# A change to a kernel

A Trainium2 kernel in raw Bass for eight cores. Each change is traced through the code before it is run; then its result is given, and at the end why.

## The inputs

From the reference program:

~~~python
D_MODEL = 2048
BATCH = 4
SEQ = 2048
DEPTH = 1
D_MIX = D_MODEL
ATTN_WIDTH = D_MIX // 2
GMLP_WIDTH = D_MIX - ATTN_WIDTH
ATTN_HEAD_DIM = 128
N_ATTN_HEADS = ATTN_WIDTH // ATTN_HEAD_DIM
DIFF_HALF = ATTN_HEAD_DIM // 2
ROPE_DIM = DIFF_HALF // 4
ROPE_THETA = 500000.0
N_GMLP_HEADS = 8
GMLP_HEAD_DIM = GMLP_WIDTH // N_GMLP_HEADS
CHUNK = 128
Q_BLOCK = 128
QK_WIDTH = N_ATTN_HEADS * 2 * DIFF_HALF
IN_WIDTH = 2 * QK_WIDTH + ATTN_WIDTH + 2 * GMLP_WIDTH
D_FF = 5632
CONV_WIDTH = 3
PLE_DIM = 256
EPS = 1e-6
kernel_name = "hybrid_diffattn_gmlp_convffn_encoder"
def setup_inputs(seed: int = 0) -> dict:
    key = jax.random.key(seed)
    ks = jax.random.split(key, 24)
    f32 = jnp.float32
    nrm = lambda k, shape, s: jax.random.normal(k, shape, f32) * s
    gain = lambda k, shape: 1.0 + 0.05 * jax.random.normal(k, shape, f32)
    L = DEPTH
    x = jax.random.normal(ks[0], (BATCH, SEQ, D_MODEL), f32)
    p = jax.random.normal(ks[1], (DEPTH, BATCH, SEQ, PLE_DIM), f32)
    positions = jnp.broadcast_to(jnp.arange(SEQ, dtype=jnp.int32), (BATCH, SEQ))
    return {
        "x": x,
        "p": p,
        "positions": positions,
        "g_mix": gain(ks[2], (L, D_MODEL)),
        "w_in": nrm(ks[3], (L, D_MODEL, IN_WIDTH), D_MODEL ** -0.5),
        "lambda_q1": nrm(ks[4], (L, DIFF_HALF), 0.1),
        "lambda_k1": nrm(ks[5], (L, DIFF_HALF), 0.1),
        "lambda_q2": nrm(ks[6], (L, DIFF_HALF), 0.1),
        "lambda_k2": nrm(ks[7], (L, DIFF_HALF), 0.1),
        "g_subln": gain(ks[8], (L, ATTN_HEAD_DIM)),
        "gmlp_ln_g": gain(ks[9], (L, GMLP_WIDTH)),
        "gmlp_ln_b": nrm(ks[10], (L, GMLP_WIDTH), 0.02),
        "w_spatial": nrm(ks[11], (L, N_GMLP_HEADS, CHUNK, CHUNK), CHUNK ** -0.5),
        "b_spatial": gain(ks[12], (L, N_GMLP_HEADS, CHUNK)),
        "w_out": nrm(ks[13], (L, D_MIX, D_MODEL), D_MIX ** -0.5),
        "g_ffn": gain(ks[14], (L, D_MODEL)),
        "w_up": nrm(ks[15], (L, D_MODEL, 2 * D_FF), D_MODEL ** -0.5),
        "conv_w": nrm(ks[16], (L, CONV_WIDTH, 2 * D_FF), CONV_WIDTH ** -0.5),
        "conv_b": nrm(ks[17], (L, 2 * D_FF), 0.02),
        "w_down": nrm(ks[18], (L, D_FF, D_MODEL), D_FF ** -0.5),
        "g_ple": gain(ks[19], (L, D_MODEL)),
        "w_ple_gate": nrm(ks[20], (L, D_MODEL, D_MODEL), D_MODEL ** -0.5),
        "w_ple_up": nrm(ks[21], (L, PLE_DIM, D_MODEL), PLE_DIM ** -0.5),
        "g_final": gain(ks[22], (D_MODEL,)),
    }
~~~

## The kernel

This version passes the check below. Parts that the changes do not touch are left out, as marked.

~~~python
import itertools
import math
import types
from contextlib import ExitStack
import numpy as np
import concourse.bass as bass
import concourse.mybir as mybir
from concourse.bass_utils import run_bass_kernel_spmd
F32 = mybir.dt.float32
BF16 = mybir.dt.bfloat16
I32 = mybir.dt.int32
AF = mybir.ActivationFunctionType
# ... lines 13 to 16 left out
NOWN = 1024
DFF = 5632
EPS = 1e-6
# ... lines 20 to 31 left out
class Reg:
    __slots__ = ("w", "r", "name")
    def __init__(self, name=""):
        self.w = None
        self.r = {}
        self.name = name
class DSem:
    def __init__(self, sem):
        self.sem = sem
        self.cnt = 0
class Eng:
    def __init__(self, name):
        self.name = name
        self.items = []
        self.sem = None
        self.cnt = 0
        self.seen = {}
        self.pending = False
        self.owned = set()
class Plan:
    def __init__(self, sems):
        self.pool = list(sems)
        self.E = {n: Eng(n) for n in ("pe", "act", "dve", "pool", "sp")}
        self.dsems = []
    def newsem(self):
        return self.pool.pop()
    def new_dsem(self):
        d = DSem(self.newsem())
        self.dsems.append(d)
        return d
    def _waits(self, e, reads, writes):
        deps = {}
        def add(tok):
            if tok is None:
                return
            sem, val = tok
            k = id(sem)
            if k in deps:
                if deps[k][1] < val:
                    deps[k] = (sem, val)
            else:
                deps[k] = (sem, val)
# ... lines 74 to 79 left out
        waits = []
        for k, (sem, val) in deps.items():
# ... lines 82 to 86 left out
            waits.append((sem, val))
# ... lines 88 to 97 left out
    def op(self, en, fn, reads=(), writes=(), inc=True):
        e = self.E[en]
        if e.sem is None or (e.cnt >= EPOCH and not e.pending):
            e.sem = self.newsem()
            e.owned.add(id(e.sem))
            e.cnt = 0
        waits = self._waits(e, reads, writes)
        tok = (e.sem, e.cnt + 1)
        e.items.append((waits, _freeze(fn), ("inc", e.sem) if inc else None))
        if inc:
            e.cnt += 1
            e.pending = False
        else:
            e.pending = True
        self._mark(tok, reads, writes)
    def dma(self, en, fn, dsem, reads=(), writes=(), after=()):
        e = self.E[en]
        waits = self._waits(e, reads, list(writes) + list(after))
        dsem.cnt += 16
        tok = (dsem.sem, dsem.cnt)
        e.items.append((waits, _freeze(fn), ("dma", dsem.sem)))
        self._mark(tok, reads, writes)
    def inherit(self, new, olds):
        for o in olds:
            for tok in ([o.w] if o.w else []) + list(o.r.values()):
                k = id(tok[0])
                if k not in new.r or new.r[k][1] < tok[1]:
                    new.r[k] = tok
    def barrier(self, engines=("pe", "act", "dve", "pool", "sp")):
        toks = []
        for n, e in self.E.items():
            assert not e.pending
            if e.sem is not None and e.cnt > 0:
                toks.append((e.sem, e.cnt))
        for d in self.dsems:
            if d.cnt > 0:
                toks.append((d.sem, d.cnt))
        for n in engines:
            e = self.E[n]
            waits = []
            for sem, val in toks:
                k = id(sem)
# ... lines 140 to 144 left out
                waits.append((sem, val))
            if waits:
                e.items.append((waits, None, None))
    def replay(self, en, eng):
        for waits, fn, post in self.E[en].items:
            for sem, val in waits:
                eng.wait_ge(sem, val)
# ... lines 152 to 157 left out
NB = 342
BLK = ((0, 342), (342, 342), (684, 342))
NT = 1026
def build_nc():
    nc = bass.Bass("TRN2", target_bir_lowering=False, dynamic_dma_scratch_size=4096)
    def din(name, shape, dt=F32):
        return nc.dram_tensor(name, list(shape), dt, kind="ExternalInput").ap()
    xo_d = din("xo", [2, 8, 128, 1024])
    xa_d = din("xa", [2, 8, 128, 1024])
    xh_d = din("xh", [2, 128, 1024])
# ... lines 168 to 187 left out
    y_d = nc.dram_tensor("y", [16, 128, NOWN], F32, kind="ExternalOutput").ap()
    TOTAL = 225000 // 4
    with ExitStack() as es:
        big = es.enter_context(nc.sbuf_tensor("big", [128, TOTAL], F32))
        ps = es.enter_context(nc.psum_tensor("ps", [128, 8, 512], F32))
        sems = [es.enter_context(nc.semaphore("s%d" % i)) for i in range(100)]
        P = Plan(sems)
        off = [0]
        def carve(nbytes):
            o = off[0]
            off[0] += (nbytes + 31) // 32 * 32
            assert off[0] <= TOTAL * 4, off[0]
            return o
        def V(o, dt, *dims):
            n = 1
            for d_ in dims:
                n *= d_
            assert o % 4 == 0
            if dt == F32 or dt == I32:
                ap = big[:, o // 4:o // 4 + n]
                if dt == I32:
                    ap = ap.bitcast(I32)
            else:
                ap = big[:, o // 4:o // 4 + (n + 1) // 2].bitcast(BF16)
                if n % 2:
                    ap = ap[:, 0:n]
            if len(dims) == 2:
                ap = ap.rearrange("p (a b) -> p a b", a=dims[0])
            elif len(dims) == 3:
                ap = ap.rearrange("p (a b c) -> p a b c", a=dims[0], b=dims[1])
            return ap
        Z1 = carve(36864)
        Z2 = carve(32768)
        Z3 = carve(32768)
        Z5 = carve(32768)
        Z4 = carve(16640)
        Z6 = carve(16640)
        NW = 6
        ZW = carve(NW * 4096)
        ZT = carve(2 * 4128)
        ZR = carve(4128)
        ZRO = carve(4128)
# ... lines 230 to 236 stand in the diff
        lams = V(carve(32), F32, 8)
        neglam = lams[:, 4:5]
        wsTb = V(carve(2048), BF16, 8, 128)
        cw = V(carve(1408), F32, 88, 4)
        rtok = V(carve(96), F32, 24)
        stat = V(carve(512), F32, 128)
        ZQ = carve(1376)
        invf = V(carve(32), F32, 8)[:, 0:1]
        xga = V(Z1, BF16, 16, 1152)
        xgb = V(Z2, BF16, 16, 1024)
        kT = V(Z3, BF16, 8, 2048)
        Vt = V(Z5, BF16, 16, 1024)
        qT = V(Z4, BF16, 8, 1040)
        mixA = qT
        uT = V(Z6, BF16, 8, 1040)
        mixG = uT
        XS = [V(Z4 + i * 4096, F32, 1024) for i in range(4)]
# ... lines 254 to 262 left out
        TO = [V(Z4 + i * 4096, F32, 1024) for i in range(2)]
        posi = V(Z4 + 8192, I32, NT)
        ang = V(Z4 + 12304, F32, NT)
        angk = V(Z6, F32, NT)
        angi = V(Z6 + 4128, I32, NT)
        gel = V(Z2, BF16, 9, 1024)
        biash = V(Z2 + 18432, F32, 8, 128)
        ut = [V(Z2 + 22528 + i * 4128, F32, 1032) for i in range(2)]
        to = Z5 + 16384
        lamv = V(to + 160, F32, 4, 64)
        lamt = V(to + 1184, F32, 2, 64)
        Pb = [V(o, BF16, 2, NB) for o in [ZT + i * 1368 for i in range(6)] + [ZS + 4104]]
        NP = len(Pb)
        XO = V(ZS, F32, 2, NB)
# ... lines 277 to 289 stand in the diff
        rffn = V(ZRO, F32, 1032)
        Rb = [Reg("bank%d" % i) for i in range(8)]
        R_c = Reg("const")
        st_i = [0]
        def stcol(n=1):
            i = st_i[0]
            if i + n > 128:
                i = 0
            st_i[0] = i + n
            return stat[:, i:i + n]
        def pe(out, lhsT, rhs, start, stop, reads, writes, inc):
            P.op("pe", lambda e: e.matmul(out, lhsT=lhsT, rhs=rhs, start=start, stop=stop), reads=reads, writes=writes, inc=inc)
        def act(out, in_, func, reads, writes, **kw):
            P.op("act", lambda e: e.activation(out=out, in_=in_, func=func, **kw), reads=reads, writes=writes)
        def tt(out, a, b, op, reads, writes, en="dve"):
            P.op(en, lambda e: e.tensor_tensor(out=out, in0=a, in1=b, op=op), reads=reads, writes=writes)
        def stt(out, a, sc, b, op0, op1, reads, writes):
            P.op("dve", lambda e: e.scalar_tensor_tensor(out=out, in0=a, scalar=sc, in1=b, op0=op0, op1=op1), reads=reads, writes=writes)
        def tsc(out, a, s1, s2, op0, op1, reads, writes, en="dve"):
            if s2 is None:
                P.op(en, lambda e: e.tensor_scalar(out=out, in0=a, scalar1=s1, scalar2=None, op0=op0), reads=reads, writes=writes)
            else:
                P.op(en, lambda e: e.tensor_scalar(out=out, in0=a, scalar1=s1, scalar2=s2, op0=op0, op1=op1), reads=reads, writes=writes)
        def cpy(out, a, reads, writes, en="dve"):
            P.op(en, lambda e: e.tensor_copy(out=out, in_=a), reads=reads, writes=writes)
        WU = []
# ... lines 316 to 320 left out
        for _ in range(3):
# ... lines 322 to 324 left out
        for n_ in GROUPS:
            gr.append((a0_, n_))
            a0_ += n_
        ffn_order = []
        for gi, (p0, npr) in enumerate(gr):
            ffn_order += [("up", gi, p) for p in range(p0 + (1 if gi else 0), p0 + npr)]
            if gi + 1 < len(gr):
                ffn_order.append(("up", gi + 1, gr[gi + 1][0]))
            ffn_order.append(("down", gi, 0))
        for kind, gi, p in ffn_order:
            if kind == "up":
                WU += [wup_d[p], wup_d[44 + p]]
            else:
                p0, npr = gr[gi]
# ... lines 339 to 346 stand in the diff
        wlive = []
        wnext = [0]
        wuse = [0]
        def pump(limit=1000, reads=()):
            while wfree and wnext[0] < min(limit, len(WU)):
                sl = wfree.pop(0)
                src = WU[wnext[0]]
                wnext[0] += 1
                dst = V(sl.o, BF16, 2048) if len(src.shape) == 2 else V(sl.o, BF16, src.shape[1], 128)
                P.dma("pool", lambda e: e.dma_start(out=dst, in_=src), sl.ds, reads=reads, writes=[sl.reg])
                wlive.append(sl)
        def take(n=1):
            got = wlive[wuse[0]:wuse[0] + n]
            assert len(got) == n
            wuse[0] += n
# ... lines 362 to 375 stand in the diff
            P.dma(en, lambda e: e.dma_start(out=dst, in_=src), P.new_dsem(), writes=[cr[nm]], after=after)
        cload("gcols", gcols, gcols_d)
        DS_x = [P.new_dsem() for _ in range(4)]
        x_i = [0]
        sq_i = [0]
        R_XS = [Reg() for _ in range(4)]
        R_SQ = [Reg() for _ in range(2)]
        R_ACC = [Reg(), Reg()]
        R_xgb = [[Reg() for _ in range(16)] for _ in range(2)]
        R_xga = [[Reg() for _ in range(16)] for _ in range(3)]
        x_q = []
        def x_issue(src):
# ... lines 388 to 390 left out
            P.dma("sp", lambda e: e.dma_start(out=XS[s], in_=src), DS_x[s], writes=[R_XS[s]])
            x_q.append(s)
# ... lines 393 to 408 left out
        def load_halo(a, i):
# ... lines 410 to 417 left out
            P.op("dve", lambda e: e.tensor_reduce(out=dst, in_=SQ[q].rearrange("p (k n) -> p n k", k=8), axis=AX.X, op=ALU.add),
                 reads=[R_SQ[q]], writes=[R_ACC[a]])
# ... lines 420 to 423 left out
        def lnexp(dst, R_dst):
            act(dst, dst, AF.Ln, [], [R_dst])
            act(dst, dst, AF.Exp, [], [R_dst], scale=-0.5)
        def rstd_bcast(acc, R_acc, n, dst, R_dst, b, scale=1.0 / D):
# ... lines 428 to 437 left out
        R_lam = Reg("lam")
# ... lines 439 to 446 left out
        def table_steps(which, n, tabs, rstd, R_r, R_t):
# ... lines 448 to 451 left out
            P.dma("sp", lambda e: e.dma_start(out=pi, in_=pos_d[which]), P.new_dsem(), writes=[cr["pos"]])
# ... lines 453 to 479 left out
        DS_k = [P.new_dsem() for _ in range(3)]
# ... lines 481 to 484 left out
        def move(st, R_st, ds, pieces, n, dstT, R_list, col, after):
            rg = Reg()
            for d0, hh, s0, m in pieces:
                P.dma("sp", lambda e: e.dma_start(out=dstT[d0:d0 + m, hh, col:col + n], in_=st[s0:s0 + m, 0:n]), ds,
                      reads=[R_st], after=after)
                R_list[hh].append(rg)
            rg.w = (ds.sem, ds.cnt)
# ... lines 492 to 528 left out
        R_roth = [Reg(), Reg()]
# ... lines 530 to 532 left out
        R_kT = [[[] for _ in range(8)] for _ in range(2)]
        R_qm = [[] for _ in range(8)]
        R_RT = [Reg() for _ in range(4)]
        R_KB = [Reg() for _ in range(6)]
        DS_kb = [P.new_dsem() for _ in range(6)]
        XB = [(xgb, R_xgb, 0, xrb, roth, R_roth, 1, 8), (xgb, R_xgb, 1, xrb, roth, R_roth, 1, 12),
# ... lines 539 to 544 left out
        def piece(blk, i):
            xg, R, bk = XB[blk][0:3]
# ... lines 547 to 550 left out
        def k_mm(t, blk, b):
            if t not in kslots:
                (kslots[t],) = take()
            xg, R, bk, xr = XB[blk][0:4]
            wt = V(kslots[t].o, BF16, 16, 128)
# ... lines 556 to 654 left out
        for _ in steps:
# ... lines 656 to 665 left out
        R_bias = Reg("bias")
        oldb = R_xgb[0] + R_xgb[1]
        P.inherit(R_bias, oldb)
        P.dma("sp", lambda e: e.dma_start(out=biash, in_=bsb_d), P.new_dsem(), writes=[R_bias])
# ... lines 670 to 672 left out
        R_gel = [Reg() for _ in range(9)]
        R_bn = Reg("bn")
# ... lines 675 to 690 left out
        R_ut = [Reg(), Reg()]
        for r in R_ut:
            P.inherit(r, oldb)
        R_u = [Reg() for _ in range(8)]
# ... lines 695 to 699 left out
        def gu_tile(t):
            (sl,) = take()
            wt = V(sl.o, BF16, 16, 128)
# ... lines 703 to 711 left out
        def spatial_bias():
            for i in range(2):
                pe(ps[:, 4 + i, :], onesb, wsTb[:, 4 * i:4 * i + 4, :].rearrange("p a b -> p (a b)"), True, True, [R_c, cr["wsT"]],
                   [Rb[4 + i]], True)
                for k in range(4):
                    hh = 4 * i + k
# ... lines 718 to 725 left out
        tsc(mr, bnmv[:, :, 1], EPS, None, ALU.add, None, [], [R_bn])
        lnexp(mr, R_bn)
        R_RQ = [R_ut[0], R_ut[1], Reg(), Reg()]
        vn_work = list(range(9))
        def vn_hook():
            for t in vn_work[:2]:
                P.op("dve", lambda e: e.tensor_scalar(out=gel[:, t, :], in0=gel[:, t, :], scalar1=bnmv[:, t, 0:1], scalar2=mr[:, t:t + 1],
                                                      op0=ALU.subtract, op1=ALU.mult), reads=[R_bn], writes=[R_gel[t]])
            del vn_work[:2]
        RQ = [ut[0], ut[1], V(ZRO + 640, F32, 342), V(ZRO + 640 + 1376, F32, 342)]
        for r in (R_RQ[2], R_RQ[3]):
# ... lines 737 to 748 stand in the diff
                pe(ps[:, b, k * 128:(k + 1) * 128], gel[:, t, hh * 128:(hh + 1) * 128], wsTb[:, hh, :], True, True,
                   [R_gel[t], cr["wsT"]], [Rb[b]], k == 3)
            stt(sx.rearrange("p (a b) -> p a b", a=4), ps[:, b, :].rearrange("p (a b) -> p a b", a=4), lncols[:, 0, hh:hh + 1],
# ... lines 752 to 759 stand in the diff
            (sl0[t],) = take()
            wt = V(sl0[t].o, BF16, 16, 128)
            bs = TB[t % 2]
            for bi, (x0, m) in enumerate(BLK):
                for kc in range(16):
                    pe(ps[:, bs[bi], 0:m], wt[:, kc, :], xga[:, kc, x0:x0 + m], kc == 0, kc == 15, [sl0[t].reg] + xra(x0, m, kc),
                       [Rb[bs[bi]]], kc == 15)
            release([sl0[t]])
        q_mm(0)
        q_mm(1)
        s1, s2 = kslot(), kslot()
        pa, ra = ps[:, 0:3, 0:NB], [Rb[0], Rb[1], Rb[2]]
        pb, rb = ps[:, 3:6, 0:NB], [Rb[3], Rb[4], Rb[5]]
        tt(b3(ut[0]), pa, b3(TC), ALU.mult, ra + R_tca, [R_ut[0]])
        tt(b3(ut[1]), pa, b3(TS), ALU.mult, ra + R_tca, [R_ut[1]])
        for bi, (x0, m) in enumerate(BLK):
            for which, (tab, base, s, op) in enumerate(((TS, 0, s1, ALU.subtract), (TC, 1, s2, ALU.add))):
                tmp, R_tmp = RQ[2 + which], R_RQ[2 + which]
                tt(tmp, ps[:, 3 + bi, 0:NB], tab[:, x0:x0 + m], ALU.mult, [Rb[3 + bi]] + R_tca, [R_tmp])
                if which == 0:
                    tt(KS[s][:, x0:x0 + m], ut[0][:, x0:x0 + m], tmp, ALU.subtract, [R_ut[0], R_tmp], [R_KS[s]])
                else:
                    tt(KS[s][:, x0:x0 + m], tmp, ut[1][:, x0:x0 + m], ALU.add, [R_ut[1], R_tmp], [R_KS[s]])
        move(KS[s1], R_KS[s1], DS_k[s1], rope_pieces(0), NT, qT, R_qm, 0, oldx)
        move(KS[s2], R_KS[s2], DS_k[s2], rope_pieces(1), NT, qT, R_qm, 0, oldx)
        for t in range(2, 8):
            q_mm(t)
            s = kslot()
            bs = TB[t % 2]
            tt(b3(KS[s]), ps[:, bs[0]:bs[0] + 3, 0:NB], b3(rown), ALU.mult, [Rb[i] for i in bs] + R_rown, [R_KS[s]])
            move(KS[s], R_KS[s], DS_k[s], rest_pieces(t - 2), NT, qT, R_qm, 0, oldx)
# ... lines 791 to 841 stand in the diff
            P.op("dve", lambda e: e.memset(qz[i], 0.0), writes=[R_qz[i]])
        def q_pad(u):
            b, hh = units[u]
            for c in range(2):
                cpy(qz[u % 2][64 * c:64 * c + 64, c, :], qT[64 * c:64 * c + 64, hh, b * NB:(b + 1) * NB], R_qm[hh] + [R_qb[hh][b]],
                    [R_qz[u % 2]])
        q_pad(0)
        def emit_qk(k):
            u, kt = k // 16, k % 16
            b, hh = units[u]
            s = k % 2
            rq = R_kT[0][hh] if kt < 8 else R_kT[1][hh]
            for c in range(2):
                pe(ps[:, 2 * s + c, 0:NB], kT[:, hh, kt * 128:(kt + 1) * 128], qz[u % 2][:, c, :], True, True,
                   (rq if kt in (0, 8) else []) + [R_qz[u % 2]], [Rb[2 * s + c]], c == 1)
            p = k % NP
            act(Pb[p], ps[:, 2 * s:2 * s + 2, 0:NB], AF.Exp, [Rb[2 * s], Rb[2 * s + 1]], [R_P[p]], scale=0.125)
        def emit_av(k):
            (b, hh), kt = units[k // 16], k % 16
            p = k % NP
            for c in range(2):
                pe(ps[:, 4 + c, 0:NB], Vt[:, kt, hh * 128:(hh + 1) * 128], Pb[p][:, c, :], kt == 0, kt == 15,
                   [R_P[p], R_V[kt][hh // 4]], [Rb[4 + c]], c == 1)
            if kt % 4 == 3:
                for w in range(8):
                    g = w % 4
                    pp = (k - 3 + w // 2) % NP
                    pe(ps[32 * g:32 * g + 32, 6, 0:NB], onesb[:, 0:32], Pb[pp][:, w % 2, :], kt == 3 and w < 4, kt == 15 and w >= 4,
# ... lines 870 to 876 stand in the diff
            cpy(S3[1], RS, [R_rs], [R_s3])
            tt(S3[2], RS, S3[1], ALU.subtract, [R_rs], [R_s3])
# ... lines 879 to 907 stand in the diff
                act(ha, hd, AF.Square, [R_h[j][b]], [R_hacc[b]])
            else:
                act(hsq, hd, AF.Square, [R_h[j][b]], [R_hsq])
                tt(ha, ha, hsq, ALU.add, [R_hsq], [R_hacc[b]])
        def wout_gen(b, ob, late=None):
            for j in range(16):
                (sl,) = take()
                wt = V(sl.o, BF16, 16, 128)
                bk = ob[j % len(ob)]
                for n_, kc in enumerate(list(range(8, 16)) + list(range(8))):
                    src = mixA if kc < 8 else mixG
                    rr = [R_qb[kc][b]] if kc < 8 else [R_u[kc - 8]]
                    pe(ps[:, bk, 0:NB], wt[:, kc, :], src[:, kc % 8, b * NB:(b + 1) * NB], n_ == 0, n_ == 15, [sl.reg] + rr, [Rb[bk]],
                       n_ == 15)
                    if n_ == 15:
                        release([sl])
                        hd = h[:, j, b * NB:(b + 1) * NB]
                        tt(hd, hd, ps[:, bk, 0:NB], ALU.add, [Rb[bk]], [R_h[j][b]])
                        if late is not None:
                            late(j, hd)
                        else:
                            later_sq.append(lambda b=b, j=j, hd=hd: add_sq(b, j, hd))
                    yield 1
        def fill(gen, n):
# ... lines 932 to 992 stand in the diff
            for b in range(3):
                acc, Ra = (hacc[:, b * NB:(b + 1) * NB], R_hacc[b]) if b < 2 else (hacc2, R_r1)
                bk = 6 + b % 2
                pe(ps[:, bk, 0:NB], onesf, acc, True, True, [Ra, R_c], [Rb[bk]], True)
                tsc(rffn[:, b * NB:(b + 1) * NB], ps[:, bk, 0:NB], 1.0 / D, EPS, ALU.mult, ALU.add, [Rb[bk]], [R_rf])
            lnexp(rffn[:, 0:NT], R_rf)
        R_hf = [Reg(), Reg()]
        R_ta = [Reg(), Reg()]
        R_sg = [Reg(), Reg()]
        R_act = [Reg() for _ in range(31)]
        actb = [V(o, BF16, 1024) for o in ACT_O]
        for r in R_hf:
            P.inherit(r, R_P)
        P.inherit(R_ta[0], [R_rm, R_r0, R_r1])
# ... lines 1007 to 1013 stand in the diff
            P.op("pool", lambda e: e.memset(hf[i][:, 0:1], 0.0), writes=[R_hf[i]])
        first_tile = [True]
        def up_pair(p):
            slot = p % 31
            for sel in range(2):
                (sl,) = take()
                wt = V(sl.o, BF16, 16, 128)
                blk = sel * 44 + p
                s = f_i[0] % 2
                f_i[0] += 1
                bs = TB[s]
                for bi, (x0, m) in enumerate(BLK):
                    for kc in range(16):
                        pe(ps[:, bs[bi], 0:m], wt[:, kc, :], hg[:, kc, x0:x0 + m], kc == 0, kc == 15, [sl.reg, R_hg[kc]], [Rb[bs[bi]]],
                           kc == 15)
                release([sl])
                if first_tile[0]:
                    first_tile[0] = False
                    ffn_rstd()
                    P.inherit(R_sg[1], R_hacc)
                tt(hf[s][:, 1:1 + NT].rearrange("p (a b) -> p a b", a=3), ps[:, bs[0]:bs[0] + 3, 0:NB], b3(rffn), ALU.mult,
                   [Rb[i] for i in bs] + [R_rf], [R_hf[s]])
                act(ta[s], hf[s][:, 1:1025], AF.Identity, [R_hf[s], cr["cw"]], [R_ta[s]], scale=cw[:, blk, 1:2], bias=cw[:, blk, 3:4])
                stt(ta[s], hf[s][:, 0:1024], cw[:, blk, 0:1], ta[s], ALU.mult, ALU.add, [R_hf[s], cr["cw"]], [R_ta[s]])
                stt(ta[s], hf[s][:, 2:1026], cw[:, blk, 2:3], ta[s], ALU.mult, ALU.add, [R_hf[s], cr["cw"]], [R_ta[s]])
                if sel == 0:
                    act(sgb[p % 2], ta[s], AF.Silu, [R_ta[s]], [R_sg[p % 2]])
                else:
# ... lines 1042 to 1048 stand in the diff
        def h2(j):
            return h[:, j, 0:1024].rearrange("p (a b) -> p a b", a=2)
        def sumsq(j):
            hd = h[:, j, 0:1024]
            if j == 0:
                act(hac3, hd, AF.Square, [R_h[j][0]], [R_ta[0]])
            else:
                act(sq2[j % 2], hd, AF.Square, [R_h[j][0]], [R_hf[j % 2]])
                tt(hac3, hac3, sq2[j % 2], ALU.add, [R_hf[j % 2]], [R_ta[0]])
        def down(gi, last):
            p0, npr = gr[gi]
            if last:
                for r in R_xp:
                    P.inherit(r, R_hg)
            for j in range(16):
                (sl,) = take()
                wt = V(sl.o, BF16, npr, 128)
# ... lines 1066 to 1078 left out
        wpu = V(Z4 + 4096, BF16, 2, 2048)
        done_dn = [0]
        ups_after = [0]
        for kind, gi, p in ffn_order:
            if kind == "up":
                up_pair(p)
                if done_dn[0] == 2:
                    ups_after[0] += 1
                    if ups_after[0] == 4:
                        cload("pT", pTb, pT_d, "pool", after=R_act[15:31])
                        cload("wpu", wpu, wpu_d, "pool", after=R_act[15:31])
            else:
                down(gi, gi == len(gr) - 1)
                done_dn[0] += 1
        gt = [V(Z4 + 12288 + i * 2048, F32, 512) for i in range(4)]
        R_gt = [Reg() for _ in range(4)]
# ... lines 1095 to 1101 stand in the diff
            sl = Slot(Z4 + 20480 + i * 4096)
            P.inherit(sl.reg, R_act[15:31])
            wfree.append(sl)
        pump()
        wgs = take(16)
        def blk_rstd(bk, b):
            c0 = bk * 512
            pe(ps[:, b, :], onesf, hac3[:, c0:c0 + 512], True, True, [R_hc[bk], R_c], [Rb[b]], True)
            tsc(rffn[:, c0:c0 + 512], ps[:, b, :], 1.0 / D, EPS, ALU.mult, ALU.add, [Rb[b]], [R_rb[bk]])
            lnexp(rffn[:, c0:c0 + 512], R_rb[bk])
# ... lines 1112 to 1115 left out
        for bk in range(2):
# ... lines 1117 to 1125 left out
        def final(bk, j, en):
            c0 = bk * 512
            hd = h[:, j, c0:c0 + 512]
            tt(hd, hd, rffn[:, c0:c0 + 512], ALU.mult, [R_rb[bk]], [R_hb[bk][j]], en)
            P.dma("sp", lambda e: e.dma_start(out=y_d[j, :, c0:c0 + 512], in_=hd), DS_y[j % 4], reads=[R_hb[bk][j]])
        DS_y = [P.new_dsem() for _ in range(4)]
# ... lines 1132 to 1141 left out
        def emit_b(bk, j, s, pb_):
            c0 = bk * 512
            hd = h[:, j, c0:c0 + 512]
# ... lines 1145 to 1158 left out
        for bk in range(2):
            c0 = bk * 512
            for j in range(16):
                wt = V(wgs[j].o, BF16, 16, 128)
# ... lines 1163 to 1186 left out
        for n_, e_ in P.E.items():
# ... lines 1188 to 1205 left out
def make_in_maps(inp):
# ... lines 1207 to 1215 left out
    gcols = ca(np.stack([cols(sq("g_mix")), cols(sq("g_ffn")), cols(sq("g_ple")), cols(np.asarray(inp["g_final"], np.float32))], axis=1))
    lncols = ca(np.stack([cols(sq("gmlp_ln_g")), cols(sq("gmlp_ln_b"))], axis=1))
# ... lines 1218 to 1274 left out
~~~

## The check

Each version is built for the chip and then run in the instruction-level simulator with its race detector on. The run must end, and the outputs must be finite and agree with the reference within bounds. A version can fail by a data race, a semaphore race, a deadlock, NaN or inf, wrong values, a read of memory that it has not written, or a refusal by the build. The simulator fills memory that was never written with NaN and refuses most reads of bytes that still belong to an earlier tile.

## Change 1, to the kernel above

~~~diff
--- before.py
+++ after.py
@@ -230,7 +230,6 @@
         ZS = carve(3 * 2080)
         onesf = V(carve(512), F32, 128)
         onesb = V(carve(256), BF16, 128)
-        selw = [V(carve(256), BF16, 128) for _ in range(2)]
         gcols = V(carve(256), F32, 4, 16)
         lncols = V(carve(64), F32, 2, 8)
         gsubc = V(carve(32), F32, 8)[:, 0:1]
@@ -277,13 +276,14 @@
         OO = V(ZS + 2736, F32, NB)
         qz = [V(o, BF16, 2, NB) for o in (ZRO + 2052, carve(1376))]
         R0, R1, RM = [V(ZR + i * 1368, F32, NB) for i in range(3)]
+        LA = V(ZR, F32, 2, NB)
         S3 = [V(ZRO + i * 684, BF16, NB) for i in range(3)]
         RS = RM
         hsq = V(ZQ, F32, NB)
         h = V(Z1, F32, 16, NT)
         ZE = Z1 + 65664
-        hg = V(Z3, BF16, 16, NT)
-        ACT_O = [Z3 + 32832 + i * 2048 for i in range(15)] + [Z4 + i * 2048 for i in range(16)]
+        hg = V(Z5 - 64, BF16, 16, NT)
+        ACT_O = [Z3 + i * 2048 for i in range(15)] + [Z4 + i * 2048 for i in range(16)]
         hf = [V(ZT + i * 4128, F32, 1032) for i in range(2)]
         ta = [V(ZR, F32, 1024), V(ZS, F32, 1024)]
         sgb = [V(ZS + 4096, BF16, 1024), V(ZE, BF16, 1024)]
@@ -339,8 +339,9 @@
                 WU += [wdn_d[j, :, p0:p0 + npr, :] for j in range(16)]
         WU += [wg_d[t] for t in range(16)]
         class Slot:
-            def __init__(self, o):
+            def __init__(self, o, once=False):
                 self.o = o
+                self.once = once
                 self.reg = Reg("w")
                 self.ds = P.new_dsem()
         wfree = [Slot(ZW + i * 4096) for i in range(NW)]
@@ -362,14 +363,11 @@
             return got
         def release(sls):
             for sl in sls:
-                wfree.append(sl)
+                if not sl.once:
+                    wfree.append(sl)
             pump()
         P.op("dve", lambda e: e.memset(onesf, 1.0), writes=[R_c])
         P.op("dve", lambda e: e.memset(onesb, 1.0), writes=[R_c])
-        P.op("dve", lambda e: e.memset(selw[0], 0.0), writes=[R_c])
-        P.op("dve", lambda e: e.memset(selw[1], 0.0), writes=[R_c])
-        for g in range(4):
-            P.op("dve", lambda e: e.memset(selw[g % 2][32 * g:32 * g + 32, :], 1.0 / 32), writes=[R_c])
         cr = {}
         def cload(nm, dst, src, en="sp", after=()):
             cr[nm] = Reg(nm)
@@ -737,12 +735,10 @@
             P.inherit(r, R_roth)
         R_qb = [[Reg() for _ in range(3)] for _ in range(8)]
         sp_i = [0]
-        def spatial():
-            if sp_i[0] >= 16:
-                return
+        def spatial_mm():
             grp, hh = sp_i[0] // 8, sp_i[0] % 8
-            b = (6, 7)[sp_i[0] % 2]
-            sx, R_sx = SPT[sp_i[0] % 2], R_SPT[sp_i[0] % 2]
+            b = 7
+            sx, R_sx = SPT[sp_i[0] % 2], R_ut[sp_i[0] % 2]
             sp_i[0] += 1
             for k in range(4):
                 t = 4 * grp + k
@@ -752,8 +748,7 @@
                 biash[:, hh, :].unsqueeze(1).broadcast_to([128, 4, 128]), ALU.mult, ALU.add, [Rb[b], R_bias, cr["lncols"]], [R_sx])
             dst = mixG[:, hh, grp * 512:(grp + 1) * 512]
             tt(dst, dst, sx, ALU.mult, [R_sx], [R_u[hh]])
-        SPT = [V(ZRO, F32, 512), V(ZRO + 2048, F32, 512)]
-        R_SPT = [Reg(), Reg()]
+        SPT = [ut[0][:, 0:512], ut[1][:, 0:512]]
         sl0 = {}
         oldx = R_XS + [R_tco, R_ang]
         def q_mm(t):
@@ -791,51 +786,57 @@
             if t == 2:
                 while vn_work:
                     vn_hook()
-                for r in R_SPT:
-                    P.inherit(r, [R_bn] + R_RQ[2:] + R_roth)
-            else:
-                for _ in range(3):
-                    spatial()
-        while sp_i[0] < 16:
-            spatial()
-        for hh in range(8):
-            pe(ps[:, 6, 2 * hh:2 * hh + 2], gel[:, 8, hh * 128:(hh + 1) * 128], wsTb[:, hh, 0:2], True, True, [R_gel[8], cr["wsT"]], [Rb[6]],
-               hh == 7)
-        hx = ut[0][:, 0:16].rearrange("p (a b) -> p a b", a=8)
-        tt(hx, ps[:, 6, 0:16].rearrange("p (a b) -> p a b", a=8), lncols[:, 0, :].unsqueeze(2).broadcast_to([128, 8, 2]), ALU.mult,
-           [Rb[6], cr["lncols"]], [R_ut[0]])
-        tt(hx, hx, biash[:, :, 0:2], ALU.add, [R_bias], [R_ut[0]])
-        tt(mixG[:, :, 1024:1026], mixG[:, :, 1024:1026], hx, ALU.mult, [R_ut[0]], R_u)
+        def spatial_halo():
+            for hh in range(8):
+                pe(ps[:, 7, 2 * hh:2 * hh + 2], gel[:, 8, hh * 128:(hh + 1) * 128], wsTb[:, hh, 0:2], True, True, [R_gel[8], cr["wsT"]], [Rb[7]],
+                   hh == 7)
+            hx = ut[0][:, 0:16].rearrange("p (a b) -> p a b", a=8)
+            tt(hx, ps[:, 7, 0:16].rearrange("p (a b) -> p a b", a=8), lncols[:, 0, :].unsqueeze(2).broadcast_to([128, 8, 2]), ALU.mult,
+               [Rb[7], cr["lncols"]], [R_ut[0]])
+            tt(hx, hx, biash[:, :, 0:2], ALU.add, [R_bias], [R_ut[0]])
+            tt(mixG[:, :, 1024:1026], mixG[:, :, 1024:1026], hx, ALU.mult, [R_ut[0]], R_u)
         R_h = [[Reg() for _ in range(3)] for _ in range(16)]
-        DS_h = [P.new_dsem() for _ in range(4)]
         oldh = R_xga[0] + R_xga[1] + R_xga[2] + oldb + R_gel + R_ut + [R_bias]
-        for bk in range(2):
-            for i in range(8):
-                src = xa_d[bk, i].rearrange("p (a b) -> p a b", a=2)
-                P.dma("sp", lambda e: e.dma_start(out=h[:, 2 * i:2 * i + 2, bk * 512:(bk + 1) * 512], in_=src), DS_h[bk], after=oldh)
-        for i in range(2):
-            src = xh_d[i].rearrange("p (a b) -> p a b", a=8)[:, :, 0:2]
-            P.dma("sp", lambda e: e.dma_start(out=h[:, 8 * i:8 * i + 8, 1024:1026], in_=src), DS_h[2], after=oldh)
-        for j in range(16):
-            R_h[j][0].w = (DS_h[0].sem, DS_h[0].cnt)
-            R_h[j][1].r = {0: (DS_h[0].sem, DS_h[0].cnt), 1: (DS_h[1].sem, DS_h[1].cnt)}
-            R_h[j][2].r = {1: (DS_h[1].sem, DS_h[1].cnt), 2: (DS_h[2].sem, DS_h[2].cnt)}
+        DS_h = [P.new_dsem() for _ in range(8)]
+        DS_hh = P.new_dsem()
+        src_h = [[xa_d[bk, i].rearrange("p (a b) -> p a b", a=2) for i in range(8)] for bk in range(2)]
+        def h_first(i, gate):
+            P.dma("sp", lambda e: e.dma_start(out=h[:, 2 * i:2 * i + 2, 0:512], in_=src_h[0][i]), DS_h[i], reads=gate, after=oldh)
+            P.dma("sp", lambda e: e.dma_start(out=h[:, 2 * i:2 * i + 2, 512:684], in_=src_h[1][i][:, :, 0:172]), DS_h[i], after=oldh)
+            for j in (2 * i, 2 * i + 1):
+                for b in range(2):
+                    R_h[j][b].w = (DS_h[i].sem, DS_h[i].cnt)
+        def h_last(i, gate, after=()):
+            P.dma("sp", lambda e: e.dma_start(out=h[:, 2 * i:2 * i + 2, 684:1024], in_=src_h[1][i][:, :, 172:512]), DS_h[i],
+                  reads=gate + [R_h[2 * i][0]], after=list(after) + oldh)
+            for j in (2 * i, 2 * i + 1):
+                R_h[j][2].w = (DS_h[i].sem, DS_h[i].cnt)
+        def h_tail(after):
+            for i in range(2):
+                src = xh_d[i].rearrange("p (a b) -> p a b", a=8)[:, :, 0:2]
+                P.dma("sp", lambda e: e.dma_start(out=h[:, 8 * i:8 * i + 8, 1024:1026], in_=src), DS_hh, after=list(after) + oldh)
+            for j in range(16):
+                R_h[j][2].r = {0: (DS_hh.sem, DS_hh.cnt)}
+        SM = h[:, 0, 684:1026]
+        LB = [h[:, 1, 684:1026], h[:, 2, 684:1026]]
+        R_sm, R_la, R_lb, R_yb = Reg(), Reg(), Reg(), Reg()
+        DS_l = P.new_dsem()
+        for r in (R_sm, R_lb):
+            P.inherit(r, oldh)
         R_P = [Reg() for _ in range(NP)]
         for r in R_P:
             P.inherit(r, R_tca + R_KS)
         R_XO, R_oo, R_qz = Reg(), Reg(), [Reg(), Reg()]
         for r in [R_XO, R_oo]:
             P.inherit(r, R_KS)
-        R_s3, R_r0, R_r1, R_rm, R_hsq = [Reg() for _ in range(5)]
+        R_s3, R_rm, R_hsq = [Reg() for _ in range(3)]
         R_rs = R_rm
-        for r in (R_r0, R_r1, R_rm):
+        for r in (R_la, R_rm):
             P.inherit(r, R_rown)
         for r in [R_s3] + R_qz:
-            P.inherit(r, [R_bn] + R_roth + R_RQ[2:] + R_SPT)
+            P.inherit(r, [R_bn] + R_roth + R_RQ[2:])
         hacc = V(ZE, F32, 684)
         R_hacc = [Reg(), Reg()]
-        for r in R_hacc:
-            P.inherit(r, oldh)
         units = [(b, hh) for b in range(3) for hh in range(8)]
         LAG = 2
         for i in range(2):
@@ -870,7 +871,13 @@
                        [R_P[pp], R_c], [Rb[6]], w == 7)
             if kt == 15:
                 cpy(XO, ps[:, 4:6, 0:NB], [Rb[4], Rb[5]], [R_XO])
-                split3(ps[:, 6, 0:NB], [Rb[6]])
+                cpy(SM, ps[:, 6, 0:NB], [Rb[6]], [R_sm])
+                yb = y_d[0, 4 * (k // 16 % 2):4 * (k // 16 % 2) + 4, 0:NB]
+                P.dma("sp", lambda e: e.dma_start(out=yb, in_=h[0:128:32, 0, 684:1026]), DS_l, reads=[R_sm], writes=[R_yb])
+                P.dma("sp", lambda e: e.dma_start(out=LA, in_=yb[0:2, :].partition_broadcast(128)), DS_l, reads=[R_yb], writes=[R_la])
+                P.dma("sp", lambda e: e.dma_start(out=h[:, 1:3, 684:1026], in_=yb[2:4, :].partition_broadcast(128)), DS_l, reads=[R_yb],
+                      writes=[R_lb])
+                R_la.w = R_lb.w = (DS_l.sem, DS_l.cnt)
         def split3(src, rr):
             cpy(S3[0], src, rr, [R_s3])
             tt(RS, src, S3[0], ALU.subtract, rr + [R_s3], [R_rs])
@@ -879,29 +886,35 @@
         def sum3(w):
             for i in range(3):
                 pe(ps[:, 7, 0:NB], w, S3[i], i == 0, i == 2, [R_s3, R_c], [Rb[7]], i == 2)
-        def post_a(u, c):
-            R, Rr = ((R0, R_r0), (R1, R_r1))[c]
-            sum3(selw[c])
-            act(R, ps[:, 7, 0:NB], AF.Ln, [Rb[7]], [Rr])
-            act(R, R, AF.Exp, [], [Rr], scale=-1.0)
-            if c == 0:
-                tt(OO, XO[:, 0, :], R, ALU.mult, [R_XO, Rr], [R_oo])
-            else:
-                stt(R, XO[:, 1, :], neglam, R, ALU.mult, ALU.mult, [R_XO, R_lam], [Rr])
-                tt(OO, OO, R, ALU.add, [Rr], [R_oo])
-                tt(RM, OO, OO, ALU.mult, [R_oo], [R_rm])
-                split3(RM, [R_rm])
+        def post_add(u):
+            for c in range(2):
+                tt(LA[:, c, :], LA[:, c, :], LB[c], ALU.add, [R_lb], [R_la])
+        def post_ln(u):
+            act(LA, LA, AF.Ln, [], [R_la])
+        def post_exp(u):
+            act(LA, LA, AF.Exp, [], [R_la], scale=-1.0)
+        def post_o(u):
+            tt(OO, XO[:, 0, :], LA[:, 0, :], ALU.mult, [R_XO, R_la], [R_oo])
+            stt(LA[:, 1, :], XO[:, 1, :], neglam, LA[:, 1, :], ALU.mult, ALU.mult, [R_XO, R_lam], [R_la])
+            tt(OO, OO, LA[:, 1, :], ALU.add, [R_la], [R_oo])
+            tt(RM, OO, OO, ALU.mult, [R_oo], [R_rm])
+            split3(RM, [R_rm])
         def post_b(u):
             sum3(onesb)
-            tsc(R0, ps[:, 7, 0:NB], 1.0 / 128, EPS, ALU.mult, ALU.add, [Rb[7]], [R_r0])
-        def post_c(u):
+            tsc(RM, ps[:, 7, 0:NB], 1.0 / 128, EPS, ALU.mult, ALU.add, [Rb[7]], [R_rm])
+        def post_rs(u, i):
+            if i == 0:
+                act(RM, RM, AF.Ln, [], [R_rm])
+            else:
+                act(RM, RM, AF.Exp, [], [R_rm], scale=-0.5)
+        def post_out(u):
             b, hh = units[u]
-            lnexp(R0, R_r0)
-            stt(mixA[:, hh, b * NB:(b + 1) * NB], OO, gsubc, R0, ALU.mult, ALU.mult, [R_oo, R_r0, R_lam], [R_qb[hh][b]])
+            stt(mixA[:, hh, b * NB:(b + 1) * NB], OO, gsubc, RM, ALU.mult, ALU.mult, [R_oo, R_rm, R_lam], [R_qb[hh][b]])
         later_sq = []
-        def flush_sq():
-            while later_sq:
+        def flush_sq(n=100):
+            while later_sq and n > 0:
                 later_sq.pop(0)()
+                n -= 1
         def add_sq(b, j, hd):
             ha = hacc[:, b * NB:(b + 1) * NB]
             if j == 0:
@@ -932,61 +945,135 @@
             for _ in range(n):
                 if next(gen, None) is None:
                     break
+        sp_done = [False]
+        wonce = []
         gen = itertools.chain(wout_gen(0, [7]), wout_gen(1, [7]))
+        FILL = [0, 0, 3, 2, 2, 2, 2, 2, 3, 2, 2, 2, 2, 3, 3, 2]
         nstep = 16 * 24
         for k in range(nstep + LAG):
+            u, st = k // 16, k % 16
+            if u == 23 and st == 0:
+                for i in range(7):
+                    sl = Slot(Z3 + i * 4096, True)
+                    P.inherit(sl.reg, R_kT[0][i] + R_kT[1][i])
+                    wfree.append(sl)
+                    wonce.append(sl.reg)
+                pump()
             if k < nstep:
                 emit_qk(k)
-            u, st = k // 16, k % 16
-            fl = 9 <= u < 24 and st in (1, 2, 3, 4, 9, 10, 11, 12)
-            if fl:
-                fill(gen, 2)
+            nf = FILL[st] if 9 <= u < 24 else 0
+            fill(gen, nf - nf // 2)
+            if u < 9 and st in (3, 8, 12):
+                if sp_i[0] < 16:
+                    spatial_mm()
+                elif not sp_done[0]:
+                    spatial_halo()
+                    sp_done[0] = True
+                    for r in R_hacc:
+                        P.inherit(r, R_ut)
             ka = k - LAG
+            if u >= 2 and st == 1:
+                post_b(u - 2)
             if ka >= 0 and ka % 16 != 0:
                 if ka % 16 == 1:
                     emit_av(ka - 1)
                 emit_av(ka)
-            if fl:
-                fill(gen, 2)
+            fill(gen, nf // 2)
+            if u >= 24:
+                continue
             if u < 23 and st == 9:
                 q_pad(u + 1)
-            if st in (7, 15):
-                flush_sq()
-            if u < 24:
-                if u >= 1 and st == 6:
-                    post_a(u - 1, 0)
-                if u >= 1 and st == 8:
-                    post_a(u - 1, 1)
-                if u >= 1 and st == 14:
-                    post_b(u - 1)
-                if u >= 2 and st == 0:
-                    post_c(u - 2)
-        post_c(22)
-        post_a(23, 0)
-        fill(gen, 16)
-        post_a(23, 1)
-        fill(gen, 16)
-        post_b(23)
-        post_c(23)
-        fill(gen, 1000)
-        flush_sq()
+            if st in (12, 14):
+                flush_sq(1)
+            gate = [R_P[k % NP]]
+            if st == 6:
+                if 1 <= u <= 4:
+                    h_first(u - 1, gate)
+                elif 7 <= u <= 8:
+                    h_first(2 * u - 10, gate)
+                    h_first(2 * u - 9, gate)
+                elif 10 <= u < 16:
+                    h_last(u - 8, gate)
+            if u >= 1:
+                if st == 8:
+                    post_add(u - 1)
+                if st == 10:
+                    post_ln(u - 1)
+                if st == 11:
+                    post_exp(u - 1)
+                if st == 11:
+                    post_o(u - 1)
+            if u >= 2:
+                if st == 3:
+                    post_rs(u - 2, 0)
+                if st == 4:
+                    post_rs(u - 2, 1)
+                if st == 5:
+                    post_out(u - 2)
         oldk = [r for l in (R_kT[0] + R_kT[1]) for r in l] + [r for l in R_V for r in l]
         R_hg = [Reg() for _ in range(16)]
         for r in R_hg:
             P.inherit(r, oldk)
-        hacc2 = R1
-        hq = [RM, R0]
+        hacc2 = LA[:, 1, :]
+        hq = [RM, LA[:, 0, :]]
+        R_r0, R_r1 = Reg(), Reg()
         R_hq = [R_rm, R_r0]
+        def hg_copy(j):
+            act(hg[:, j, 0:2 * NB], h[:, j, 0:2 * NB], AF.Copy, [R_h[j][0], R_h[j][1], cr["gcols"]], [R_hg[j]], scale=gcols[:, 1, j:j + 1])
         def late(j, hd):
-            act(hg[:, j, 0:2 * NB], h[:, j, 0:2 * NB], AF.Copy, [R_h[j][0], R_h[j][1], cr["gcols"]], [R_hg[j]], scale=gcols[:, 1, j:j + 1])
             if j == 0:
                 act(hacc2, hd, AF.Square, [R_h[j][2]], [R_r1])
             else:
                 act(hq[j % 2], hd, AF.Square, [R_h[j][2]], [R_hq[j % 2]])
                 tt(hacc2, hacc2, hq[j % 2], ALU.add, [R_hq[j % 2]], [R_r1])
             act(hg[:, j, 2 * NB:NT], hd, AF.Copy, [R_h[j][2], cr["gcols"]], [R_hg[j]], scale=gcols[:, 1, j:j + 1])
-        for _ in wout_gen(2, [0, 1, 2, 3, 4, 5], late):
-            pass
+        lsl = {}
+        def wl(j, n0, n1):
+            if n0 == 0:
+                (lsl[j],) = take()
+            sl = lsl[j]
+            wt = V(sl.o, BF16, 16, 128)
+            bk = j % 6
+            for n_ in range(n0, n1):
+                kc = (n_ + 8) % 16
+                src = mixA if kc < 8 else mixG
+                rr = [R_qb[kc][2]] if kc < 8 else [R_u[kc - 8]]
+                pe(ps[:, bk, 0:NB], wt[:, kc, :], src[:, kc % 8, 2 * NB:NT], n_ == 0, n_ == 15, [sl.reg] + rr, [Rb[bk]], n_ in (14, 15))
+            if n1 == 16:
+                release([sl])
+                hd = h[:, j, 2 * NB:NT]
+                tt(hd, hd, ps[:, bk, 0:NB], ALU.add, [Rb[bk]], [R_h[j][2]])
+                late(j, hd)
+        post_rs(22, 0)
+        post_rs(22, 1)
+        post_out(22)
+        fill(gen, 1000)
+        post_add(23)
+        for i in range(2):
+            h_last(i, [], [R_sm, R_lb])
+        h_tail([R_sm, R_lb])
+        post_ln(23)
+        post_exp(23)
+        post_o(23)
+        flush_sq()
+        for j in range(8):
+            hg_copy(j)
+        for j in range(4):
+            wl(j, 0, 15)
+        post_b(23)
+        post_rs(23, 0)
+        post_rs(23, 1)
+        post_out(23)
+        for r in (R_r0, R_r1):
+            P.inherit(r, [R_la])
+        for j in range(8, 16):
+            hg_copy(j)
+        for j in range(4, 6):
+            wl(j, 0, 15)
+        for j in range(6):
+            wl(j, 15, 16)
+        for j in range(6, 16):
+            wl(j, 0, 16)
         R_rf = Reg("rffn")
         def ffn_rstd():
             P.inherit(R_rf, [R_s3] + R_qz)
@@ -1007,7 +1094,7 @@
         P.inherit(R_ta[1], [R_XO, R_oo] + R_P)
         P.inherit(R_sg[0], [R_XO, R_oo] + R_P)
         for i in range(31):
-            P.inherit(R_act[i], oldk if i < 15 else [r for l in R_qb for r in l] + [r for l in R_qm for r in l] + R_u)
+            P.inherit(R_act[i], oldk + wonce if i < 15 else [r for l in R_qb for r in l] + [r for l in R_qm for r in l] + R_u)
         f_i = [0]
         dn_i = [0]
         for i in range(2):
@@ -1042,7 +1129,7 @@
                     tt(actb[slot], ta[s], sgb[p % 2], ALU.mult, [R_ta[s], R_sg[p % 2]], [R_act[slot]])
         PB = [(6, 7), (0, 1), (2, 3), (4, 5)]
         R_xp = [Reg() for _ in range(16)]
-        xp = V(Z3, BF16, 16, 1024)
+        xp = V(Z5, BF16, 16, 1024)
         sqb = hf
         sq2 = [V(ZT, F32, 1024), V(ZT + 4128, F32, 1024)]
         hac3 = ta[0]
@@ -1095,7 +1182,7 @@
         for r in R_gt:
             P.inherit(r, R_act[15:31])
         for i in range(8):
-            sl = Slot(Z3 + 32832 + i * 4096 - 64)
+            sl = Slot(Z3 + i * 4096)
             P.inherit(sl.reg, R_act[0:15] + R_hg)
             wfree.append(sl)
         for i in range(2):
~~~

### Trace

1. Hunks in order.
   - `selw` and its memsets are removed. `LA` is added over `R0`/`R1` in ZR.
   - `hg` moves to `Z5 - 64`, the first 15 `ACT_O` slots and the 8 late gate slots move to Z3, and `xp` moves to Z5.
   - `Slot` gets `once`, and `release` skips such slots.
   - `spatial` becomes `spatial_mm` and `spatial_halo`, on bank 7 with `ut` scratch, run inside attention.
   - The h load is split into `h_first`, `h_last` and `h_tail`, on `DS_h[0..7]` and `DS_hh`.
   - Softmax sums go through `SM`, DRAM `y_d` rows, `LA` and `LB` on `DS_l`.
   - The post steps are recut, with a `FILL` table, seven one-use weight slots over `kT`, and `wl`.

2. Sums. Matmul `w` writes group `g = w % 4` with `Pb[pp][:, w % 2, :]`, so groups 0 and 2 hold c=0 and groups 1 and 3 hold c=1. `h[0:128:32, ...]` takes one row per group. `yb[0:2]` goes to `LA` and `yb[2:4]` to `LB`. `post_add` forms g0+g2 and g1+g3. The values are right, and `selw` has no remaining reader.

3. `DS_l`. First unit: the store takes it to 16, and both loads read `R_yb`, so they wait for 16. They end at 32 and 48, and `R_la.w = R_lb.w` is set to 48. Next unit: the store writes `R_yb`, whose readers carry 48, so it waits for 48 before issue. The load after it waits for 64 with only that store in flight. `R_sm` carries 16, 64, ..., and the loads behind such a value are issued only after it is reached. Every waited value is unambiguous.

4. `SM` and `LB` occupy rows 0 to 2, columns 684:1026. In the loop `h_last` runs for u=10..15 with i=2..7, rows 4 to 15. i=0 and 1 and `h_tail` come after `post_add(23)` with `after` on `R_sm, R_lb`. No overlap remains.

5. Spatial. There are 17 calls, three per unit: u=0..4 take 15, u=5 takes the sixteenth at st 3 and the halo at st 8. `gel`, `biash` and `ut` lie in h rows 8 to 15. `h_first(0..3)` at u=1..4 touches rows 0 to 7, and `h_first(4..7)` at u=7,8 takes `oldh` after the halo. `hacc` overlaps the tail of `ut[1]`, and `P.inherit(r, R_ut)` follows the halo.

6. Bank 7. `wout_gen` yields once per matmul, so a group could be open when `sum3` clears the bank's bits. `FILL` sums to 16 over st 2..8 and 16 over st 9..15, and is 0 at st 0 and 1, where `post_b` runs. The group is always closed there. For b=1, u=17 starts j=0 at st 2. kc=7 is matmul 15, emitted at st 8, after `post_out(15)` at st 5. For b=0 the same holds at u=9.

7. One-use slots. Does the DMA into `kT` row 6 at k=368 wait for the kt 9..15 reads of unit 22, since `rq` is passed only for kt 0 and 8? The inherited token covers the reads up to kt=8 only. But at k=367 the second `fill` emits matmul 15 of a tile after `emit_qk(367)`, and `release` pumps a Pool DMA that waits for that matmul. Pool meets this wait before the seven new DMAs. The Trainium skill says MATMULs complete in program order, so rows 0 to 6 are no longer read. The slots hold tiles 34 to 40, all `wl` tiles. `wonce` covers their later reuse by `actb`.

8. `hg` starts 64 bytes inside row 7 of `kT`; `actb` ends at Z3+30720, below Z3+32704. `oldk` includes `R_V`, marked on every AV matmul, the last of which follows the last QK. `wl(j, 0, 15)` leaves out n_=15, which is kc=7, until `post_out(23)`. `R_r0` and `R_r1` inherit `R_la` before `late` writes them.

9. `h_first`. The two DMAs are
   `... h[:, 2 * i:2 * i + 2, 0:512] ... DS_h[i], reads=gate, after=oldh` and
   `... h[:, 2 * i:2 * i + 2, 512:684] ... DS_h[i], after=oldh`.
   For i=0 they run at u=1, st 6, k=22. `gate = [R_P[k % NP]]`, and NP is 7 (six in ZT and one in ZS), so the gate is `R_P[1]`. In `dma`, `dsem.cnt += 16` makes the first token `(DS_h[0], 16)`, and `self._mark(tok, reads, writes)` records it as a reader of `R_P[1]`. The second DMA takes the count to 32, is given no `reads`, and leaves that token alone.

10. Who waits on the 16? `act(Pb[p], ..., [R_P[p]], scale=0.125)` writes `R_P[1]` again at k=29, u=1, st 13. A writer of a Reg waits for its readers' tokens; `inherit` shows that tokens in `.r` are meant as such waits. The body of `_waits` that collects them is partly left out. ScalarE has not met `DS_h[0]` before, so the wait `DS_h[0] >= 16` has nothing earlier to cover it.

11. Is the second DMA held until 16 has been reached? Its only dependencies are `oldh`, with no wait on `DS_h[0]`. SP issues it straight behind the first, so both are in flight on one semaphore while ScalarE waits for 16. The Trainium skill's DMA page says completion is not FIFO per issuing engine, that such a wait can be met by the later DMA's increments, and calls for one semaphore per in-flight slot. The wait at 16 can therefore be met by the first DMA, the second, or a mix.

12. Is it the same elsewhere? `h_first(1..7)` repeats it at u=2..4 and twice each at u=7,8. `R_h[j][b].w` is reassigned to the full 32, so the data waits are sound. `h_last` waits on `R_h[2 * i][0]`, which stands behind 32, before adding its 16; its gate token is 48 and final. `h_tail` exposes only its final count. In `move`, several DMAs share one `ds`, but each one reads `R_st`, so the token of that semaphore advances to the last count. The gate in `h_first` is the exception because only its first DMA carries it.

13. Remaining points. `DS_h`, `DS_hh`, `DS_l` and the seven new Slots add 13 semaphores to a pool of 100; the total depends on the left-out `EPOCH`. In the changed code the dependencies point backwards in emission order, so no cycle appears there. The `Pb` data itself stays ordered by the AV matmuls' tokens, so values are not harmed by the loose wait.

14. Weighing. The one fault found is the intermediate wait `DS_h[i] >= 16` while a second unordered DMA increments the same semaphore, first met at k=29. It exists on every schedule as an ambiguous wait, even though it corrupts nothing. The forecast is a semaphore race reported by the detector. The remaining doubt is the left-out collection of reader tokens, and whether the detector orders two DMAs of one queue.

Verdict before the run: it fails with a semaphore race (chance of passing: 27 in 100).

### Result

The version failed with a semaphore race.

~~~text
SemaphoreRace: Activation (I-13173) waits for semaphore $166 s66 >= 16, which can be met by SP (I-18962) (incremented it to 16) and also by SP (I-18963) (incremented it to 32): on hardware the wait may pass after either.
~~~

## Trying a fix

Steps 9 to 11 found this fault: s66 is a `DS_h[i]`, I-18962 and I-18963 are the two `h_first` DMAs, and I-13173 is the later ScalarE exp waiting at 16. The gated `R_P` needs a reader token of 32, which the second DMA can supply.

~~~diff
--- before.py
+++ after.py
@@ -803,5 +803,5 @@
         def h_first(i, gate):
             P.dma("sp", lambda e: e.dma_start(out=h[:, 2 * i:2 * i + 2, 0:512], in_=src_h[0][i]), DS_h[i], reads=gate, after=oldh)
-            P.dma("sp", lambda e: e.dma_start(out=h[:, 2 * i:2 * i + 2, 512:684], in_=src_h[1][i][:, :, 0:172]), DS_h[i], after=oldh)
+            P.dma("sp", lambda e: e.dma_start(out=h[:, 2 * i:2 * i + 2, 512:684], in_=src_h[1][i][:, :, 0:172]), DS_h[i], reads=gate, after=oldh)
             for j in (2 * i, 2 * i + 1):
                 for b in range(2):
~~~

The second DMA now also reads the gate, so the exp waits for 32, both DMAs together; `move` already advances a shared token this way. The third DMA, to 48, is issued only behind 32. No semaphore or byte is added, and both DMAs precede the exp without depending on it, so no cycle appears. All eight `h_first` calls are covered. The remaining risk is a second race in the recut tail or the one-use slots that this report hid. Chance of passing: 82 in 100.

The patched version passed the check.

The run confirms that the shared count is settled once the later Exp waits for both gated DMAs; the patched version was not run on a chip. It cures the fault. That the second token replaces the first rests on the left-out body of `_mark`, which the pass bears out. ScalarE now has to wait for the second transfer too, which `Pb` does not need. A semaphore of its own for the second DMA would also do, if the waits on `h` then took both counts.

## Why change 1 failed

A wait for at least a count is sound if every increment that it does not count is ordered after the wait or after the increments that it counts. The second `h_first` DMA was ordered after neither, and the message reports that either DMA can meet the wait; the Trainium skill's DMA page describes the same hazard for two DMAs in flight on one semaphore. Before the change the h loads passed only `after=oldh`, and `R_h` took the counts once all were queued, so no `Reg` exposed a partial one. The h DMA never touches `Pb`, and the matmul readers still order that buffer, so by the code an early pass corrupts nothing: only the checker objects.

The trace in hindsight. The trace's forecast was right, and steps 9 to 11 decided it. Step 8's "starts 64 bytes inside row 7" is false if counted from the row's start: `Z5 - 64` is Z3+32704, 4032 bytes into row 7, its last 64 bytes; the conclusion there stands. Step 5's placing of `ut` in h rows 8 to 15 is not exact either: `ut[1]` runs 1984 bytes past the end of `h`, which is the tail that `hacc` overlaps; its ordering stands. Other numbers hold: `FILL` gives 16 and 16, tiles 34 to 40, 13 added semaphores. Step 10 rested on the left-out collection in `_waits`; the first result settles that reader tokens make waits, and settles step 14's doubt that the detector might order the increments of these two DMAs of one queue. The semaphore total in step 13 also rested on left-out lines; the build got past it, and the patched version adds no semaphore.

To carry over. When a DMA's count becomes a token in a Reg, even one passed in `reads` only as a timing gate, find which engine later waits on that token. Then check that every other DMA that raises the semaphore, and that the count leaves out, is ordered after that wait or after the increments that it counts.
